# A change to a kernel

A Trainium2 kernel in Tile. Each change is traced through the code before it is run; then its result is given, and at the end why.

## The inputs

From the reference program:

~~~python
D_MODEL = 1024
BATCH = 1
SEQ = 512
DEPTH = 2
CHUNK = 64
Q_BLOCK = 128
NORM_EPS = 1e-6
CONV_K = 4
D_FF = 2816
N_MEM = 256
SSD_HEADS = 8
SSD_HEAD_DIM = 64
SSD_WIDTH = SSD_HEADS * SSD_HEAD_DIM
SSD_GROUPS = 2
SSD_STATE = 64
SSD_CONV_DIM = SSD_WIDTH + 2 * SSD_GROUPS * SSD_STATE
SSD_IN = SSD_WIDTH + SSD_CONV_DIM + SSD_HEADS
MLA_HEADS = 4
MLA_Q_LORA = 256
MLA_KV_LORA = 128
MLA_NOPE = 64
MLA_ROPE = 32
MLA_V = 64
MLA_WIDTH = MLA_HEADS * MLA_V
MLA_IN = MLA_Q_LORA + MLA_KV_LORA + MLA_ROPE
ROPE_THETA = 10000.0
GDN_HEADS = 4
GDN_DK = 64
GDN_DV = 64
GDN_QK_WIDTH = GDN_HEADS * GDN_DK
GDN_WIDTH = GDN_HEADS * GDN_DV
GDN_CONV_DIM = 2 * GDN_QK_WIDTH + GDN_WIDTH
GDN_IN = GDN_CONV_DIM + GDN_WIDTH + 2 * GDN_HEADS
D_MIX = SSD_WIDTH + MLA_WIDTH + GDN_WIDTH
IN_COLS = SSD_IN + MLA_IN + GDN_IN
XA_HEADS = 4
XA_HEAD_DIM = D_MODEL // XA_HEADS
N_NORMS = 9
FFN1_PRE = 0
FFN1_POST = 1
MIX_PRE = 2
MIX_POST = 3
MEM_NORM = 4
XA_PRE = 5
XA_POST = 6
FFN2_PRE = 7
~~~

The reference program's inputs, by name, type and shape:

~~~text
x: float32 [1, 512, 1024]
mem: float32 [1, 256, 1024]
positions: int32 [1, 512]
norm_g: float32 [2, 9, 1024]
ffn_w_up: float32 [2, 2, 1024, 5632]
ffn_w_down: float32 [2, 2, 2816, 1024]
w_in: float32 [2, 1024, 2736]
ssd_conv_w: float32 [2, 4, 768]
ssd_conv_b: float32 [2, 768]
ssd_dt_bias: float32 [2, 8]
ssd_a_log: float32 [2, 8]
ssd_d: float32 [2, 8]
ssd_norm_g: float32 [2, 512]
mla_q_norm_g: float32 [2, 256]
mla_w_uq: float32 [2, 256, 384]
mla_kv_norm_g: float32 [2, 128]
mla_w_ukv: float32 [2, 128, 512]
gdn_conv_w: float32 [2, 4, 768]
gdn_dt_bias: float32 [2, 4]
gdn_a_log: float32 [2, 4]
gdn_norm_g: float32 [2, 64]
w_out: float32 [2, 1024, 1024]
xa_w_q: float32 [2, 1024, 1024]
xa_w_kv: float32 [2, 1024, 2048]
xa_w_o: float32 [2, 1024, 1024]
~~~

## The kernel

This version passes the check below. Parts that the changes do not touch are left out, as marked.

~~~python
from contextlib import ExitStack
import numpy as np
import concourse.bass as bass
import concourse.tile as tile
from concourse import mybir
from concourse._compat import with_exitstack
F32 = mybir.dt.float32
F32R = mybir.dt.float32r
I32 = mybir.dt.int32
AF = mybir.ActivationFunctionType
ALU = mybir.AluOpType
AX = mybir.AxisListType
PSUM = bass.MemoryType.PSUM
P = 128
D = 1024
S = 512
NT = S // P
KD = D // P
FF = 2816
NF = FF // P
NM = 256
EPS = 1e-6
C_Z = 0
C_XBC = 512
C_DT = 1280
C_MLA = 1288
C_GDN = 1704
C_GZ = 2472
XA_SCALE = 256 ** -0.5
MLA_SCALE = 96 ** -0.5
NEG = -1.0e30
def bc(ap, axis, n):
    a = ap.unsqueeze(axis)
    shape = list(a.shape)
    shape[axis] = n
    return a.to_broadcast(shape)
def flat(ap):
    return ap.rearrange("p a b -> p (a b)")
def hf(ap, f):
    return ap.rearrange("p (j f) n -> p f j n", f=2)[:, f]
OUT_ORDER = [6, 7, 0, 1, 2, 3, 4, 5]
LAG = 80.0
class Clock:
    def __init__(self):
        self.t = dict.fromkeys("TVSG", 0.0)
        self.stream = None
    def op(self, e, cost):
        s = self.stream
        if s is None:
            self.t[e] += cost
            return
        start = self.t[e] if s.last == e else max(self.t[e], s.t + LAG)
        self.t[e] = start + cost
        s.t, s.last = max(s.t, start + cost), e
def free_size(ap):
    n = 1
    for d in ap.shape[1:]:
        n *= d
    return n
class Engine:
    def __init__(self, clock, key, eng):
        self.clock, self.key, self.eng = clock, key, eng
        self.table = None
    def __getattr__(self, name):
        f = getattr(self.eng, name)
        def call(*args, **kw):
            self.clock.op(self.key, self.cost(name, args, kw))
            return f(*args, **kw)
        return call
    def cost(self, name, args, kw):
        out = kw["out"] if "out" in kw else args[0]
        n = free_size(out)
        if self.key == "T":
            if name == "transpose":
                return 107.0
            m, k = free_size(args[1]), free_size(args[2])
            return max(0.83 * m, 0.417 * k) if args[1].dtype == F32R else 1.667 * max(m, k)
        if self.key == "V":
            src = kw.get("in_", kw.get("in0", args[1] if len(args) > 1 else None))
            n = max(n, free_size(src)) if hasattr(src, "shape") else n
            fast = name in ("tensor_copy", "tensor_scalar")
            return 75.0 + n * (0.55 if fast else 1.04)
        if self.key == "S":
            load = kw["func"] in (AF.Exp, AF.Silu) and kw["func"] != self.table
            if load:
                self.table = kw["func"]
            return 190.0 + 1280.0 * load + 0.83 * n + (93.0 if kw.get("accum_out") is not None else 0.0)
        if name == "dma_start":
            return 100.0
        if kw.get("op") == ALU.pow:
            return 300.0 + 165.0 * n
        return 180.0 + n * (2.1 if name == "tensor_tensor" else 1.1)
class Event:
    def __init__(self):
        self.t = None
class Stream:
    def __init__(self, gen, prio):
        self.gen, self.prio = gen, prio
        self.t, self.last, self.next = 0.0, None, "T"
        self.wait = None
        self.done = Event()
class Trunk:
    def __init__(self, ctx, tc, a):
        self.tc, self.nc, self.a = tc, tc.nc, a
        self.last = {}
        self.clock = Clock()
        self.T, self.V, self.SC, self.G = (Engine(self.clock, k, e) for k, e in (
            ("T", self.nc.tensor), ("V", self.nc.vector), ("S", self.nc.scalar), ("G", self.nc.gpsimd)))
        E = ctx.enter_context
        self.const = E(tc.tile_pool(name="const", bufs=1))
        self.main = E(tc.tile_pool(name="main", bufs=1))
        self.wp = E(tc.tile_pool(name="wp", bufs=1))
        self.gp = E(tc.tile_pool(name="gp", bufs=2))
        self.tmp = E(tc.tile_pool(name="tmp", bufs=1))
        self.st = E(tc.tile_pool(name="st", bufs=4))
        self.cur = E(tc.tile_pool(name="pa", bufs=4, space=PSUM))
        self.alt = E(tc.tile_pool(name="pb", bufs=4, space=PSUM))
        self.dr = E(tc.tile_pool(name="dr", bufs=1, space=bass.MemoryType.DRAM))
        self.h = [self.main.tile([P, D], F32, name=f"h{t}") for t in range(NT)]
        self.xhi = self.main.tile([P, KD, S], F32R, name="xhi")
        self.xlo = self.main.tile([P, KD, S], F32R, name="xlo")
    def sel(self, out, in_, pattern, base, mult, op):
        self.nc.gpsimd.affine_select(out=out, in_=in_, pattern=pattern, base=base,
                                     channel_multiplier=mult, compare_op=op, fill=0.0)
    def setup_early(self):
        nc, c = self.nc, self.const
        self.ones = c.tile([P, P], F32, name="ones")
        nc.gpsimd.memset(self.ones, 1.0)
        self.ident = c.tile([P, P], F32, name="ident")
        self.sel(self.ident, self.ones, [[-1, P]], 0, 1, ALU.is_equal)
        self.mhalf = c.tile([P, 1], F32, name="mhalf")
        nc.gpsimd.memset(self.mhalf, -0.5)
    def setup(self):
        nc, c = self.nc, self.const
        ones = self.ones
        self.tri = c.tile([P, P], F32, name="tri")
        self.sel(self.tri, ones, [[1, P]], 0, -1, ALU.is_ge)
        self.strict_r = c.tile([P, P], F32R, name="strict_r")
        self.sel(self.strict_r, ones, [[-1, P]], 0, 1, ALU.is_gt)
        self.strict = self.strict_r.bitcast(F32)
        m = c.tile([P, 8, 16], F32, name="bmask")
# ... lines 142 to 145 left out
        m = c.tile([P, 8, 16], F32, name="nmask")
# ... lines 147 to 150 left out
        for w in (16, 32):
            nb = P // (2 * w)
            m = c.tile([P, P], F32, name=f"off{w}")
# ... lines 154 to 161 left out
    def params(self):
        nc, c, a = self.nc, self.const, self.a
        L = 2
        rows = c.tile([P, P], F32, name="prow")
        r = 0
        self.pcol = {}
        def put(key, ap):
            nonlocal r
            n = ap.shape[0]
            nc.gpsimd.dma_start(out=rows[r:r + n, :], in_=ap)
            self.pcol[key] = r
            r += n
        for l in range(L):
# ... lines 175 to 179 left out
        self.pc = c.tile([P, r], F32, name="pc")
# ... lines 181 to 183 left out
        def bcast(*parts):
            t = c.tile([P, L, sum(n for _, n in parts)], F32, name="b_" + parts[0][0])
            o = 0
            for name, n in parts:
                nc.gpsimd.dma_start(out=t[:, :, o:o + n], in_=bc(a[name], 0, P))
                o += n
            return t
# ... lines 191 to 195 left out
        nc.vector.tensor_scalar(out=self.nega, in0=self.nega, scalar1=-1.0, scalar2=None, op0=ALU.mult)
    def pcv(self, key, l, j):
        k = self.pcol[(key, l)] + j
        return self.pc[:, k:k + 1]
    def rope(self):
        nc, c = self.nc, self.const
        with self.tc.tile_pool(name="rp", bufs=1) as rp:
            posi = rp.tile([P, NT], I32, name="posi")
            nc.gpsimd.dma_start(out=posi, in_=self.a["positions"].rearrange("b (t p) -> p (b t)", p=P))
            pos = rp.tile([P, NT], F32, name="pos")
            nc.vector.tensor_copy(pos, posi)
            inv = (np.float32(1.0) / (np.float32(10000.0) ** (np.arange(0, 32, 2, dtype=np.float32) / np.float32(32)))).astype(np.float32)
            ang = rp.tile([P, NT, 16], F32, name="ang")
            for j in range(16):
                nc.vector.tensor_scalar(out=ang[:, :, j], in0=pos, scalar1=float(inv[j]), scalar2=None, op0=ALU.mult)
            MAGIC = 1.5 * 2.0 ** 23
            k = rp.tile([P, NT, 16], F32, name="kk")
            kh = rp.tile([P, NT, 16], F32, name="kh")
# ... lines 214 to 226 left out
            PI = float(np.float32(np.pi))
            PI = PI if PI <= np.pi else float(np.nextafter(np.float32(PI), np.float32(0)))
            cc = rp.tile([P, NT, 16], F32, name="cc")
            wrap = rp.tile([P, NT, 16], F32, name="wrap")
# ... lines 231 to 233 left out
            for t in (ang, cc):
                ts(out=t, in0=t, scalar1=PI, scalar2=-PI, op0=ALU.min, op1=ALU.max)
            self.cos = c.tile([P, NT, 2, 16], F32, name="cos")
            self.sin = c.tile([P, NT, 2, 16], F32, name="sin")
# ... lines 238 to 240 left out
    def A(self, name="A"):
        return self.cur.tile([P, S], F32, name=name, tag="ps")
    def B(self, name="B"):
        return self.alt.tile([P, S], F32, name=name, tag="ps")
    def split(self, hi, lo, src):
        return [self.SC.activation(out=hi, in_=src, func=AF.Copy),
                self.V.tensor_tensor(out=lo, in0=src, in1=hi.bitcast(F32), op=ALU.subtract)]
    def in_order(self, key, ins):
        prev = self.last.get(key)
        if prev is not None:
            self.tc.add_manual_dep(ins.ins, prev.ins.name,
                                   mybir.DependencyInfo(mybir.DependencyClass.NoSync, mybir.DependencyReason.DATA),
                                   reason="in_order")
        self.last[key] = ins
    def raw(self, w, k0, nk, *cols):
        if len(cols) == 2 and isinstance(cols[0], int):
            cols = (cols,)
        n = sum(c[1] for c in cols)
        t = self.wp.tile([P, 1024], F32, name="wraw", tag="wraw", bufs=4)
        v = t[:, :nk * n].rearrange("p (k c) -> p k c", k=nk)
        o = 0
        for c0, m in cols:
            d = self.nc.sync.dma_start(out=v[:, :, o:o + m], in_=w[k0 * P:(k0 + nk) * P, c0:c0 + m].rearrange("(k p) c -> p k c", p=P))
            self.in_order("wd", d)
            o += m
        return v
    def parts(self, raw):
        nk, n = raw.shape[1:]
        m = nk * n
        hi = self.wp.tile([P, 1024], F32R, name="whi", tag="whi", bufs=3)[:, :m].rearrange("p (k c) -> p k c", k=nk)
        lo = self.wp.tile([P, 1024], F32R, name="wlo", tag="wlo", bufs=3)[:, :m].rearrange("p (k c) -> p k c", k=nk)
        sh, sl = self.split(flat(hi), flat(lo), flat(raw))
        self.in_order("wh", sh)
        self.in_order("wl", sl)
        return hi, lo
    def unit(self, *args):
        return self.parts(self.raw(*args))
    def gain(self, i, g):
        t = self.gp.tile([P, D], F32, name="gt", tag="gt")
        self.nc.gpsimd.dma_start(out=t, in_=bc(self.a["norm_g"][i, g], 0, P))
        return t
    def rstd(self, ss, n, c=1.0):
        G = self.G
        k = ss.shape[1]
        G.tensor_scalar(out=ss, in0=ss, scalar1=1.0 / (n * c * c), scalar2=EPS / (c * c), op0=ALU.mult, op1=ALU.add)
        G.tensor_tensor(out=ss, in0=ss, in1=self.mhalf.to_broadcast([P, k]) if k > 1 else self.mhalf, op=ALU.pow)
    def pre(self, src, g, hi, lo, t, bank=None):
        nc = self.nc
        ss = self.st.tile([P, 1], F32, name="ss1", tag="ss1")
        xn = self.tmp.tile([P, D], F32, name="xn", tag="xn")
        nc.scalar.activation(out=xn, in_=src, func=AF.Square, accum_out=ss)
        self.rstd(ss, D)
        nc.vector.scalar_tensor_tensor(out=xn, in0=src, scalar=ss, in1=g, op0=ALU.mult, op1=ALU.mult)
        for q in range(2):
            ps = (bank or self.A)("tp").rearrange("p (j n) -> p j n", j=4)
# ... lines 296 to 300 left out
    def post(self, t, ps, g, c):
        nc = self.nc
        ss2 = self.st.tile([P, 2], F32, name="ss2", tag="ss2")
        ss = self.st.tile([P, 1], F32, name="ss3", tag="ss3")
        y = self.tmp.tile([P, D], F32, name="y", tag="y")
        for q in range(2):
            nc.scalar.activation(out=y[:, q * 512:(q + 1) * 512], in_=ps[q], func=AF.Square, accum_out=ss2[:, q:q + 1])
        nc.gpsimd.tensor_tensor(out=ss, in0=ss2[:, 0:1], in1=ss2[:, 1:2], op=ALU.add)
        self.rstd(ss, D, c)
        for q in range(2):
            sl = slice(q * 512, (q + 1) * 512)
            nc.vector.scalar_tensor_tensor(out=y[:, sl], in0=ps[q], scalar=ss, in1=g[:, sl], op0=ALU.mult, op1=ALU.mult)
            nc.vector.tensor_tensor(out=self.h[t][:, sl], in0=self.h[t][:, sl], in1=y[:, sl], op=ALU.add)
    def mm3(self, out, w, k, x, first, last):
        mm = self.T.matmul
        mm(out, w[0][:, k], x[0], start=first, stop=False)
        mm(out, w[0][:, k], x[1], start=False, stop=False)
        mm(out, w[1][:, k], x[0], start=False, stop=last)
    def mm3x(self, outs, x, w, k, first, last):
        mm = self.T.matmul
        n = w[0].shape[-1] // len(outs)
        for a, b, f, e in ((0, 0, first, False), (0, 1, False, False), (1, 0, False, last)):
            for q, o in enumerate(outs):
                mm(o, x[a], w[b][:, k, q * n:(q + 1) * n], start=f, stop=e)
    def chan(self, ps, w, c0, c1, hi=None, lo=None):
        hi = self.xhi if hi is None else hi
        lo = self.xlo if lo is None else lo
        for k in range(KD):
            self.mm3(ps[:, c0:c1], w, k, (hi[:, k, c0:c1], lo[:, k, c0:c1]), k == 0, k == KD - 1)
    def chans(self, units, sink, nj):
        held = []
# ... lines 332 to 360 left out
    def down(self, x, w, nk, gpost, c, gpre, begun=None):
        order = list(range(nk))
        banks = (self.B, self.A)
        if begun is not None:
            first, order, units = begun
            units = [units[i] for i in sorted(units)[-3:]]
            banks = (self.A, self.B)
        for half in range(2):
            ts = (2 * half, 2 * half + 1)
            bank = banks[half]
            tail = []
            if half:
                order = order[::-1]
                tail = order[-3:]
            if begun is not None and not half:
                ps, todo = first, []
            else:
                ps, todo = {t: [bank("dn") for _ in range(2)] for t in ts}, order
            for i, k in enumerate(todo):
                u = units.pop(0) if begun is not None and units else self.unit(w, k, 1, 0, D)
                if k in tail:
                    tail[tail.index(k)] = (i, k, u)
# ... lines 383 to 385 left out
            for t in ts:
                for i, k, u in tail:
                    self.mm3x(ps[t], x(k, t), u, 0, i == 0, i == nk - 1)
                if half:
                    self.post(t, ps[t], gpost, c)
                    if gpre is not None:
                        self.pre(self.h[t], gpre, self.xhi, self.xlo, t, bank)
            if not half:
                for t in ts:
                    self.post(t, ps[t], gpost, c)
                if gpre is not None:
                    for t in ts:
                        self.pre(self.h[t], gpre, self.xhi, self.xlo, t, bank)
            if gpre is None:
                self.finish(ts)
        if begun is None:
            self.cur, self.alt = self.alt, self.cur
    def finish(self, ts):
        for t in ts:
            self.nc.sync.dma_start(out=self.a["out"][0, t * P:(t + 1) * P, :], in_=self.h[t])
    def ffn(self, l, j, gpost, gnext):
        nc, tc = self.nc, self.tc
        wup, wdown = self.a["ffn_w_up"][l, j], self.a["ffn_w_down"][l, j]
        with tc.tile_pool(name="ffn", bufs=1, reuse_waits="tile") as pool:
            hid = []
            gate = []
            def sink(i, ps):
                if i % 2 == 0:
                    gate.append(ps)
                    return
                sg = pool.tile([P, S], F32, name="sg", tag="sg", bufs=1)
                hh = pool.tile([P, S], F32, name="hh", tag="hh", bufs=2)
                nc.scalar.activation(out=sg, in_=gate.pop(), func=AF.Silu)
                nc.vector.tensor_tensor(out=hh, in0=sg, in1=ps, op=ALU.mult)
                t = pool.tile([P, 2, S], F32R, name=f"hid{i // 2}")
                self.split(t[:, 0], t[:, 1], hh)
                hid.append(t)
# ... lines 423 to 425 left out
    def mixer(self, l, gains):
        nc, tc, a = self.nc, self.tc, self.a
        self.l, self.w = l, a["w_in"][l]
        self.hd = self.dr.tile([NT, P, D], F32, name=f"hd{l}")
        for t in range(NT):
            nc.sync.dma_start(out=self.hd[t], in_=self.h[t])
        self.zs = [self.h[t][:, 0:512] for t in range(NT)]
        self.zg = [self.h[t][:, 512:768] for t in range(NT)]
        self.wTs = [self.h[t][:, 768:1024].rearrange("p (j n) -> p j n", j=2) for t in range(NT)]
        with tc.tile_pool(name="mx", bufs=1, reuse_waits="tile") as mx:
            self.mx = mx
            ET = mybir.EngineType
            with tc.manual_schedule(engines={ET.PE, ET.DVE, ET.Activation, ET.Pool}):
                weave = Weave(self)
                weave.run()
            for t in range(NT):
                nc.sync.dma_start(out=self.h[t], in_=self.hd[t])
            gpost, gnext = self.gain(*gains[0]), self.gain(*gains[1]) if gains[1] else None
            self.down(lambda k, t: (self.xhi[:, k, t * P:(t + 1) * P], self.xlo[:, k, t * P:(t + 1) * P]),
                      a["w_out"][l], KD, gpost, 1.0, gnext, (self.out_ps, OUT_ORDER, weave.u))
    def cross(self, l, gpost, gnext):
        nc, tc, a = self.nc, self.tc, self.a
        V, G, SC, T = nc.vector, nc.gpsimd, nc.scalar, nc.tensor
        with tc.tile_pool(name="xa", bufs=1, reuse_waits="tile") as xa:
            oT = xa.tile([P, 2, KD, S], F32R, name="oT")
            kT = xa.tile([P, KD, NM], F32, name="xkT")
            vt = xa.tile([P, 2, D], F32, name="xvt")
            with tc.tile_pool(name="xm", bufs=1, reuse_waits="tile") as xm:
                gm = xm.tile([P, D], F32, name="gm")
                G.dma_start(out=gm, in_=bc(a["norm_g"][l, 4], 0, P))
                mhi = xm.tile([P, KD, NM], F32R, name="mhi")
                mlo = xm.tile([P, KD, NM], F32R, name="mlo")
                for i in range(2):
                    mt = xm.tile([P, D], F32, name="mt", tag="mt", bufs=1)
# ... lines 460 to 477 left out
            with tc.tile_pool(name="xh", bufs=1, reuse_waits="tile") as xh:
                qts = {}
                def sink(i, ps):
                    h, m = divmod(i, 2)
                    if m == 0:
                        qts[h] = xh.tile([P, 2, S], F32, name="xq", tag="xq", bufs=2)
                    SC.activation(out=qts[h][:, m], in_=ps, func=AF.Copy)
                    if m == 1:
                        self.xhead(xh, h, qts[h], kT, vt, oT)
# ... lines 487 to 489 left out
    def xhead(self, xh, h, qT, kT, vt, oT):
        nc = self.nc
        V, G, SC, T = nc.vector, nc.gpsimd, nc.scalar, nc.tensor
        pr = xh.tile([P, NT, NM], F32, name="xp", tag="xp", bufs=2)
        su = xh.tile([P, NT], F32, name="xsu", tag="xsu", bufs=2)
        mx = xh.tile([P, NT], F32, name="xmx", tag="xmx", bufs=2)
        for q in range(2):
            ps = self.B("xs").rearrange("p (t n) -> p t n", t=2)
            for i in range(2):
                t = 2 * q + i
                for m in range(2):
                    T.matmul(ps[:, i], qT[:, m, t * P:(t + 1) * P], kT[:, 2 * h + m], start=(m == 0), stop=(m == 1))
            V.tensor_reduce(out=mx[:, 2 * q:2 * q + 2], in_=ps, axis=AX.X, op=ALU.max)
            G.tensor_scalar(out=mx[:, 2 * q:2 * q + 2], in0=mx[:, 2 * q:2 * q + 2], scalar1=-XA_SCALE, scalar2=0.0, op0=ALU.mult, op1=ALU.add)
            for i in range(2):
                t = 2 * q + i
                SC.activation(out=pr[:, t], in_=ps[:, i], func=AF.Exp, scale=XA_SCALE, bias=mx[:, t:t + 1], accum_out=su[:, t:t + 1])
            V.reciprocal(out=su[:, 2 * q:2 * q + 2], in_=su[:, 2 * q:2 * q + 2])
            for i in range(2):
                t = 2 * q + i
                V.tensor_scalar(out=pr[:, t], in0=pr[:, t], scalar1=su[:, t:t + 1], scalar2=None, op0=ALU.mult)
        pT = xh.tile([P, 2, S], F32, name="xpT", tag="xpT", bufs=2)
# ... lines 512 to 524 left out
    def run(self):
        self.setup_early()
        g = self.gain(0, 0)
        for t in range(NT):
            self.nc.sync.dma_start(out=self.h[t], in_=self.a["x"][0, t * P:(t + 1) * P, :])
            self.pre(self.h[t], g, self.xhi, self.xlo, t)
        self.setup()
        for l in range(2):
            self.ffn(l, 0, self.gain(l, 1), self.gain(l, 2))
            self.mixer(l, ((l, 3), (l, 5)))
            self.cross(l, self.gain(l, 6), self.gain(l, 7))
            self.ffn(l, 1, self.gain(l, 8), self.gain(1, 0) if l == 0 else None)
class Weave:
    def __init__(self, trunk):
        self.k = k = trunk
        self.T, self.V, self.S, self.G = k.T, k.V, k.SC, k.G
        self.streams = []
        self.ev = {}
        self.room = {"cur": 4, "b": 4, "w": 3, "t1": 6, "t2": 4, "sr": 2, "pair": 5, "yv": 2, "xdt": 2, "o": 2,
                     "prep": 2, "cv": 4, "am": 4}
        self.pairs = [0, 1, 2, 3, 4]
        self.yvs = [0, 1]
        self.free_banks = [0] * 4
        self.lent = {}
        self.claim = True
        self.u = {}
    def spawn(self, gen, prio):
        s = Stream(gen, prio)
        cur = self.k.clock.stream
        s.t = cur.t if cur is not None else 0.0
        self.streams.append(s)
        return s.done
    def event(self, name):
        return self.ev.setdefault(name, Event())
    def fire(self, name):
        self.event(name).t = self.k.clock.stream.t
    def delay(self, t):
        self.k.clock.stream.t += t
    def free(self, **kw):
        for k, n in kw.items():
            self.room[k] += n
    def ready(self, s):
        w = s.wait
        if isinstance(w, Event):
            return w.t is not None
        return w is None or all(self.room[k] >= n for k, n in w.items())
    def start(self, s):
        clock = self.k.clock
        t = max(s.t, s.wait.t) if isinstance(s.wait, Event) else s.t
        e = s.next
        return t if e is None else max(clock.t[e], t if s.last == e else t + LAG)
    def run(self):
        clock = self.k.clock
        base = max(clock.t.values())
        for e in clock.t:
            clock.t[e] = base
        self.begin()
        for s in self.streams:
            s.t = base
        while self.streams:
            best = None
            for s in sorted(self.streams, key=lambda s: s.prio):
                if self.ready(s):
                    t = self.start(s)
                    if best is None or t < best[0] - 1.0:
                        best = (t, s)
            assert best is not None, [(s.gen.__name__, s.wait) for s in self.streams]
            s = best[1]
            if isinstance(s.wait, Event):
                s.t, s.last = max(s.t, s.wait.t), None
            elif s.wait is not None:
                for k, n in s.wait.items():
                    self.room[k] -= n
            s.wait = s.next = None
            clock.stream = s
            try:
                y = next(s.gen)
                if isinstance(y, str):
                    s.next = y
                else:
                    s.wait = self.event(y) if isinstance(y, tuple) else y
            except StopIteration:
                self.streams.remove(s)
                s.done.t = s.t
            clock.stream = None
    def t1(self, name, shape=None):
        return self.k.mx.tile(shape or [P, 4, 64], F32, name=name, tag="t1", bufs=6)
    def t2(self, name, shape=None):
        return self.k.mx.tile(shape or [P, 4, P], F32, name=name, tag="t2", bufs=4)
    def pair(self):
        i = self.pairs.pop()
        if i == 4:
            t = self.k.tmp.tile([P, 2, 4, P], F32, name="xn", tag="xn")
        else:
            t = self.k.mx.tile([P, 2, 4, P], F32, name=f"pair{i}")
        return i, t[:, 0], t[:, 1]
    def unpair(self, *ids):
        self.pairs.extend(ids)
        self.free(pair=len(ids))
    def bank(self, name):
        i = self.free_banks.pop()
        ps = (self.k.A if i else self.k.B)(name)
        self.lent[id(ps)] = (i, ps)
        return ps
    def drop(self, *banks):
        for ps in banks:
            i, _ = self.lent.pop(id(ps))
            self.put(i)
    def put(self, i):
        if i and self.claim:
            self.free(cur=1)
        else:
            self.free_banks.append(i)
            self.free(b=1)
    def reclaim(self):
        self.claim = True
        while 1 in self.free_banks:
            self.free_banks.remove(1)
            self.room["b"] -= 1
            self.free(cur=1)
    def split(self, hi, lo, src):
        yield "S"
        self.S.activation(out=hi, in_=src, func=AF.Copy)
        yield "V"
        self.V.tensor_tensor(out=lo, in0=src, in1=hi.bitcast(F32), op=ALU.subtract)
    def rstd(self, ss, n):
        yield "G"
        self.k.rstd(ss, n)
    def seg(self, hl, t, h0, out):
# ... lines 654 to 656 left out
        for i, (e, E) in enumerate((("V", self.V), ("G", self.G))):
            r = k.mx.tile([P, 4, P], F32R, name="sr", tag="sr", bufs=2)
            yield e
            E.tensor_tensor(out=r, in0=bc(k.tri, 1, 4), in1=bc(hl[:, i, t, h0:h0 + 4].bitcast(F32), 2, P), op=ALU.mult)
            yield "T"
            self.T.matmul(ps, k.strict_r, flat(r), start=(i == 0), stop=(i == 1))
        self.free(sr=2)
        yield "S"
        self.S.activation(out=flat(out), in_=ps, func=AF.Exp)
        self.drop(ps)
    def conv(self, y, ps, key, m, bias):
        k, l = self.k, self.k.l
        yield "S"
        self.S.activation(out=y, in_=ps, func=AF.Copy, scale=k.pcv(key, l, 18 + m))
        yield "V"
        for i in range(1, 4):
            self.V.scalar_tensor_tensor(out=y[:, i:], in0=ps[:, :S - i], scalar=k.pcv(key, l, (3 - i) * 6 + m),
                                        in1=y[:, i:], op0=ALU.mult, op1=ALU.add)
        self.put(1)
        yield "S"
        self.S.activation(out=y, in_=y, func=AF.Silu, **({"bias": bias} if bias is not None else {}))
    def begin(self):
        k = self.k
        mx = k.mx
        k.gd = mx.tile([P, NT, 16], F32, name="gd")
        k.yvs = k.tmp.tile([P, 2, 8, 64], F32, name="y", tag="y")
        k.qkv = [mx.tile([P, 12, 64], F32, name=f"qkv{t}") for t in range(NT)]
        k.ss8 = [mx.tile([P, 8], F32, name=f"ss8_{t}") for t in range(NT)]
        k.qdT = mx.tile([P, 2, S], F32, name="qdT")
        k.BC = [mx.tile([P, S], F32, name=f"BC{i}") for i in range(2)]
        k.cx, k.cv, k.Am, k.QK, k.ut, k.kTs, k.cq = {}, {}, {}, {}, {}, {}, []
        k.scr1 = k.dr.tile([NT, P, 4, 16], F32, name=f"scr1_{k.l}")
        k.scr2 = k.dr.tile([2, 2, 64, 256], F32, name=f"scr2_{k.l}")
# ... lines 690 to 694 left out
        for h in range(2):
            self.spawn(self.solve(h), 4 + 0.1 * h)
        for t in range(NT):
            self.spawn(self.inverse(t), 3 + 0.1 * t)
# ... lines 699 to 703 left out
    def feed(self):
# ... lines 705 to 713 left out
        for i in range(len(todo)):
            if i == n:
                yield ("cq",)
            while len(raws) < min(len(todo), i + (4 if i < n - 4 else 2)):
                if len(raws) == n:
                    k.wq = k.wp.tile([P, 1024], F32, name="wraw", tag="wraw", bufs=4)[:, :768].rearrange("p (k c) -> p k c", k=2)
# ... lines 720 to 727 left out
        k, T = self.k, self.T
        def chan(ps, u, c0, c1):
            for kk in range(KD):
                if kk % 2 == 0:
                    yield "T"
                k.mm3(ps[:, c0:c1], u, kk, (k.xhi[:, kk, c0:c1], k.xlo[:, kk, c0:c1]), kk == 0, kk == KD - 1)
# ... lines 734 to 748 left out
        held = []
# ... lines 750 to 796 left out
    def gconv(self, i, ps):
        k, T, V, SC = self.k, self.T, self.V, self.S
        yield {"cv": 1}
        k.cv[i] = k.mx.tile([P, S], F32, name="cv", tag="cv", bufs=4)
# ... lines 801 to 823 left out
        self.free(cv=2)
    def gz(self, ps):
        k, V, G, SC = self.k, self.V, self.G, self.S
# ... lines 827 to 838 left out
    def gates(self):
        k, T, V, SC = self.k, self.T, self.V, self.S
        mx, l = k.mx, k.l
        yield ("gates",)
        beta = mx.tile([P, NT, 4], F32, name="beta")
        x1, z, s, q, p = (mx.tile([P, NT, 12], F32, name="sp" + c) for c in "xzsqp")
# ... lines 845 to 859 left out
        V.scalar_tensor_tensor(out=p, in0=p, scalar=1.0, in1=s, op0=ALU.add, op1=ALU.mult)
        V.tensor_scalar(out=x1, in0=x1, scalar1=0.0, scalar2=None, op0=ALU.max)
        V.scalar_tensor_tensor(out=p, in0=p, scalar=2.0, in1=x1, op0=ALU.mult, op1=ALU.add)
        V.tensor_tensor(out=q, in0=p, in1=bc(k.nega[:, l, :], 1, NT), op=ALU.mult)
# ... lines 864 to 867 left out
        for i, w in enumerate((k.tri, k.strict, k.ones)):
            T.matmul(ps[:, i * m:(i + 1) * m], w, flat(q), start=True, stop=True)
        e = mx.tile([P, 3, NT, 12], F32, name="ed")
        hl = mx.tile([P, 2, NT, 12], F32R, name="hl")
# ... lines 872 to 879 left out
        fac = mx.tile([P, NT, 8], F32, name="fac")
        gdec = mx.tile([P, NT, 2], F32, name="gdec")
        k.sdec = mx.tile([P, NT, 4], F32, name="sdec")
# ... lines 883 to 893 left out
    def gtile(self, t):
        k, T, V, G, SC = self.k, self.T, self.V, self.G, self.S
        mx = k.mx
# ... lines 897 to 900 left out
        G.tensor_scalar(out=rn[:, 0:4], in0=rn[:, 0:4], scalar1=64.0, scalar2=64 * EPS, op0=ALU.mult, op1=ALU.add)
        G.tensor_scalar(out=rn[:, 4:8], in0=rn[:, 4:8], scalar1=1.0, scalar2=EPS, op0=ALU.mult, op1=ALU.add)
        G.tensor_tensor(out=rn, in0=rn, in1=k.mhalf.to_broadcast([P, 8]), op=ALU.pow)
        yield "V"
        V.tensor_tensor(out=x[:, 0:8], in0=x[:, 0:8], in1=bc(rn, 2, 64), op=ALU.mult)
        yield ("dec",)
        yield {"t1": 3, "t2": 2, "am": 1}
        beta, fac, ge = k.beta, k.fac, k.ed
        E = self.t2("E")
        yield from self.seg(k.hl, t, 0, E)
        yield "G"
        G.tensor_tensor(out=E, in0=E, in1=bc(k.tri, 1, 4), op=ALU.mult)
# ... lines 913 to 919 left out
        yield "T"
        for ps, o, src in ((p1, 0, flat(x[:, 4:8])), (p2, 256, flat(x[:, 0:4])), (p2, 0, flat(kb)), (p1, 256, flat(qd))):
            for j in range(2):
                T.transpose(ps[:, o + j * P:o + j * P + P], src[:, j * P:(j + 1) * P], k.ident)
        yield "S"
        SC.activation(out=flat(kT), in_=p1[:, 0:256], func=AF.Copy)
        SC.activation(out=rT.rearrange("p j x n -> p x j n"), in_=p2.rearrange("p (x j n) -> p x j n", x=2, j=2), func=AF.Copy)
        SC.activation(out=k.qdT[:, :, t * P:(t + 1) * P], in_=p1[:, 256:512].rearrange("p (j n) -> p j n", j=2), func=AF.Copy)
        self.drop(p1, p2)
        self.free(t1=2)
        A = k.Am[t] = mx.tile([P, 4, P], F32, name="Am", tag="Am", bufs=4)
        Q = k.QK[t] = mx.tile([P, 4, P], F32, name="QK", tag="QK", bufs=4)
        for f in range(2):
# ... lines 933 to 936 left out
            for j in range(2):
                T.matmul(ps[:, j], kT[64 * f:64 * f + 64, j, :], rT[64 * f:64 * f + 64, j], start=True, stop=True)
            yield "V"
            V.tensor_tensor(out=hf(A, f), in0=ps[:, :, 0], in1=hf(E, f), op=ALU.mult)
            V.tensor_tensor(out=hf(Q, f), in0=ps[:, :, 1], in1=hf(E, f), op=ALU.mult)
            self.drop(pk)
        self.free(t1=1, t2=1)
        dm = self.t2("dm", [P, 4, 8, 16])
        d16 = mx.tile([P, 4, 16], F32, name="d16", tag="d16", bufs=1)
        yield "V"
        V.tensor_tensor(out=dm, in0=A.rearrange("p h (b j) -> p h b j", b=8), in1=bc(k.nmask, 1, 4), op=ALU.mult)
        V.tensor_reduce(out=d16, in_=dm.rearrange("p h b j -> p h j b"), axis=AX.X, op=ALU.add)
        yield "G"
        G.dma_start(out=k.scr1[t], in_=d16)
        self.free(t2=1)
        G.tensor_tensor(out=x[:, 0:4], in0=x[:, 4:8], in1=bc(fac[:, t, 4:8], 2, 64), op=ALU.mult)
        G.tensor_tensor(out=x[:, 4:8], in0=x[:, 4:8], in1=bc(ge[:, 1, t, 0:4], 2, 64), op=ALU.mult)
        self.fire(("d16", t))
        yield ("qkv", 2, t)
        yield "G"
        G.tensor_tensor(out=x[:, 8:12], in0=x[:, 8:12], in1=bc(beta[:, t], 2, 64), op=ALU.mult)
    def solve(self, half):
        k, V, G = self.k, self.V, self.G
        mx = k.mx
        yield ("d16", 2 * half)
        yield ("d16", 2 * half + 1)
        yield {"t1": 1}
        Bn = mx.tile([64, 16, 16], F32, name="Bn", tag="Bn", bufs=1)
        U0 = mx.tile([64, 16, 16], F32, name="U0", tag="U0", bufs=1)
        p0 = flat(self.t1("p0")[0:64]).rearrange("p (i j) -> p i j", j=16)
        pr = p0[:, 0:15]
        yield "G"
        for h in range(4):
            G.dma_start(out=Bn[16 * h:16 * h + 16],
                        in_=k.scr1[2 * half:2 * half + 2, :, h, :].rearrange("t (b i) j -> (t b) i j", i=16))
        k.sel(U0, k.ones[0:64, 0:1].unsqueeze(2).to_broadcast([64, 16, 16]), [[1, 16], [-1, 16]], 0, 0, ALU.is_equal)
        self.delay(2500.0)
        for i in range(14, -1, -1):
            n = 15 - i
            yield "V"
            V.tensor_tensor(out=pr[:, :n, :n], in0=U0[:, i + 1:, i + 1:], in1=bc(Bn[:, i, i + 1:], 2, n), op=ALU.mult)
            yield "V"
            V.tensor_reduce(out=U0[:, i, i + 1:], in_=pr[:, :n, :n].rearrange("p k j -> p j k"), axis=AX.X, op=ALU.add)
        yield "V"
        V.tensor_copy(p0, U0.rearrange("p i j -> p j i"))
        ut = mx.tile([P, 2, 8, 16], F32, name="ut", tag="ut", bufs=2)
        yield "G"
        for x in range(2):
            G.dma_start(out=k.scr2[half, x], in_=flat((U0, p0)[x]))
        for x in range(2):
            G.dma_start(out=ut[:, x], in_=k.scr2[half, x].rearrange("(g b) (i j) -> (b i) g j", b=8, j=16))
        self.free(t1=1)
        self.delay(5000.0)
        k.ut[half] = ut
        self.fire(("ut", half))
    def inverse(self, t):
        k, T, V, G, SC = self.k, self.T, self.V, self.G, self.S
        yield ("ut", t // 2)
        yield {"pair": 2}
        A, x = k.Am[t], k.qkv[t]
# ... lines 997 to 999 left out
        G.tensor_tensor(out=Ao, in0=A, in1=bc(k.offm[16], 1, 4), op=ALU.mult)
        yield "V"
        for i, dst in ((1, Tm), (0, U)):
            src = k.ut[t // 2][:, i].rearrange("p (h t) j -> p t h j", h=4)[:, t % 2]
            V.tensor_tensor(out=dst.rearrange("p h (b j) -> p h b j", b=8), in0=bc(src, 2, 8),
                            in1=bc(k.bmask, 1, 4), op=ALU.mult)
        v4 = lambda ps: ps.rearrange("p (h n) -> p h n", h=4)
        for wd in (16, 32):
# ... lines 1008 to 1010 left out
            for h in range(4):
                T.matmul(v4(py)[:, h], Ao[:, h], Tm[:, h], start=True, stop=True)
            yield "S"
            SC.activation(out=flat(Y), in_=py, func=AF.Copy)
            self.drop(py)
            if wd == 16:
# ... lines 1017 to 1023 left out
            for h in range(4):
                T.matmul(pt[sl, h, sl], U[sl, h, sl], Y[sl, h, sl], start=True, stop=True)
            for h in range(4):
                T.matmul(pu[:, h], Y[:, h], U[:, h], start=True, stop=True)
            yield "V"
            V.tensor_tensor(out=Tm[sl, :, sl], in0=Tm[sl, :, sl], in1=pt[sl, :, sl], op=ALU.subtract)
# ... lines 1030 to 1032 left out
        py = self.bank("iy")
        yield "T"
        for h in range(4):
            T.matmul(v4(py)[64:128, h, 0:64], A[0:64, h, 64:128], Tm[0:64, h, 0:64], start=True, stop=True)
        self.free(am=1)
        yield "S"
        SC.activation(out=Y[64:128, :, 0:64], in_=v4(py)[64:128, :, 0:64], func=AF.Copy)
# ... lines 1040 to 1043 left out
        for h in range(4):
            T.matmul(v4(pu)[0:64, h, 0:64], Y[64:128, h, 0:64], U[64:128, h, 64:128], start=True, stop=True)
        yield "S"
        SC.activation(out=U[0:64, :, 64:128], in_=v4(pu)[0:64, :, 0:64], func=AF.Copy, scale=-1.0)
# ... lines 1048 to 1051 left out
        for h in range(4):
            T.matmul(pv[:, h * 64:(h + 1) * 64], U[:, h], x[:, 8 + h, :], start=True, stop=True)
        for h in range(4):
            j, f = divmod(h, 2)
            T.matmul(pw[64 * f:64 * f + 64, j * P:(j + 1) * P], x[:, h, :], U[:, h], start=True, stop=True)
        yield "S"
        SC.activation(out=flat(x[:, 8:12]), in_=pv[:, :256], func=AF.Copy)
        SC.activation(out=k.wTs[t], in_=pw[:, :256].rearrange("p (j n) -> p j n", j=2), func=AF.Copy, scale=-1.0)
        self.drop(pv, pw)
        self.unpair(i1, i2)
        self.fire(("uw", t))
    def rec(self):
        k, T, V, G, SC = self.k, self.T, self.V, self.G, self.S
        St = None
        for t in range(NT):
            yield ("uw", t)
            x, wT = k.qkv[t], k.wTs[t]
            if t:
# ... lines 1070 to 1072 left out
                for f in range(2):
                    for j in range(2):
                        T.matmul(bk[f][:, j * 64:j * 64 + 64], wT[64 * f:64 * f + 64, j, :], St[64 * f:64 * f + 64, j, :], start=True, stop=True)
                yield "V"
                for f in range(2):
# ... lines 1078 to 1081 left out
            if t < NT - 1:
# ... lines 1083 to 1085 left out
                for h in range(4):
                    j, f = divmod(h, 2)
                    T.matmul(ps[64 * f:64 * f + 64, j * 64:j * 64 + 64], x[:, 4 + h, :], x[:, 8 + h, :], start=True, stop=True)
                Sn = k.mx.tile([P, 2, 64], F32, name="Sg", tag="Sg", bufs=3)
                yield "V"
# ... lines 1091 to 1098 left out
    def gout(self, t, St):
        k, T, V, G, SC = self.k, self.T, self.V, self.G, self.S
        mx = k.mx
# ... lines 1102 to 1104 left out
        o = mx.tile([P, 4, 64], F32, name="o", tag="o", bufs=2)
# ... lines 1106 to 1120 left out
        rn = mx.tile([P, 4], F32, name="orn", tag="orn", bufs=2)
# ... lines 1122 to 1124 left out
        self.free(t1=1)
# ... lines 1126 to 1135 left out
        self.free(o=1)
# ... lines 1137 to 1140 left out
    def sconv(self, i, ps):
        k = self.k
        if i < 4:
            yield {"cv": 1}
        y = k.mx.tile([P, S], F32, name="cv", tag="cv", bufs=4) if i < 4 else k.BC[i - 4]
        yield from self.conv(y, ps, "scw", i, k.pcv("scb", k.l, i))
        k.cx[i] = y
        self.fire(("xs", i))
    def sz(self, ps):
        k, SC = self.k, self.S
        for t in range(NT):
            yield "S"
            SC.activation(out=k.zs[t], in_=ps[t], func=AF.Silu)
            self.put(1)
            self.fire(("z", t))
    def ssd(self, t):
        k, T, V, G, SC = self.k, self.T, self.V, self.G, self.S
        mx, l, BC = k.mx, k.l, k.BC
# ... lines 1159 to 1170 left out
        xdt = mx.tile([P, 8, 64], F32, name="xdt", tag="xdt", bufs=2)
# ... lines 1172 to 1193 left out
        self.free(t1=1)
        yield {"b": 1}
        pb = self.bank("py")
        py = pb.rearrange("p (h d) -> p h d", d=64)
# ... lines 1198 to 1205 left out
        if t < NT - 1:
# ... lines 1207 to 1212 left out
            Bt = mx.tile([P, P], F32, name="Bt", tag="Bt", bufs=1)
# ... lines 1214 to 1224 left out
            Hn = mx.tile([P, 4, 64], F32, name="Hn", tag="Hn", bufs=3)
# ... lines 1226 to 1238 left out
        self.free(xdt=1)
# ... lines 1240 to 1257 left out
        ss = mx.tile([P, 2], F32, name="sss", tag="sss", bufs=2)
# ... lines 1259 to 1263 left out
        self.free(t1=2)
# ... lines 1265 to 1278 left out
        self.free(yv=1)
        self.fire(("sy", t))
    def mproj(self, ps):
        k, V, G, SC = self.k, self.V, self.G, self.S
        mx = k.mx
        yield {"w": 1}
        for t in range(NT):
            if t % 2 == 0:
                c2 = k.wp.tile([P, 1024], F32, name="cq", tag=("whi", "wlo")[t // 2], bufs=3)
                k.cq += [c2[:, 0:416], c2[:, 416:832]]
            cq, p = k.cq[t], ps[t]
            ss = mx.tile([P, 2], F32, name="mss", tag="mss", bufs=4)
# ... lines 1291 to 1297 left out
        k, V, G, SC = self.k, self.V, self.G, self.S
        cq = k.cq[t]
        yield "G"
        G.tensor_scalar(out=ss[:, 0:1], in0=ss[:, 0:1], scalar1=0.5, scalar2=0.0, op0=ALU.mult, op1=ALU.add)
# ... lines 1302 to 1309 left out
    def mla(self):
        k, nc, a = self.k, self.k.nc, self.k.a
        gt = k.gp.tile([P, D], F32, name="gt", tag="gt")
        k.sng, k.wkv = gt[:, 0:512], gt[:, 512:1024]
        nc.sync.dma_start(out=k.sng, in_=bc(a["ssd_norm_g"][k.l], 0, P))
        nc.sync.dma_start(out=k.wkv, in_=a["mla_w_ukv"][k.l])
        k.vt = k.gp.tile([P, D], F32, name="gt", tag="gt").rearrange("p (t h d) -> p t h d", t=NT, h=4)
        yield ("proj",)
        for t in range(NT):
            self.spawn(self.prep(t), 30 + t)
    def prep(self, t):
        k, T, V, G, SC = self.k, self.T, self.V, self.G, self.S
        mx, l = k.mx, k.l
# ... lines 1323 to 1344 left out
        T.matmul(pk, cT[2], k.wkv, start=True, stop=True)
# ... lines 1346 to 1349 left out
        R = self.t1("R", [P, 5, 2, 16])
# ... lines 1351 to 1368 left out
        self.free(t1=3)
# ... lines 1370 to 1377 left out
        kT = k.kTs[t] = mx.tile([P, 4, P], F32, name="mkT", tag="Am", bufs=4)[0:96]
# ... lines 1379 to 1383 left out
        self.free(t2=2)
# ... lines 1385 to 1390 left out
        self.free(prep=1, t2=1)
    def head(self, t, h, qT):
        k, T, V, G, SC = self.k, self.T, self.V, self.G, self.S
        mx = k.mx
# ... lines 1395 to 1405 left out
        mx1 = mx.tile([P, 1], F32, name="mx1", tag="mx1", bufs=8)
        su = mx.tile([P, 1], F32, name="su", tag="su", bufs=8)
# ... lines 1408 to 1439 left out
_INS = ['x', 'mem', 'positions', 'norm_g', 'ffn_w_up', 'ffn_w_down', 'w_in', 'ssd_conv_w', 'ssd_conv_b',
# ... lines 1441 to 1443 left out
_OUTS = [((1, 512, 1024), 'float32')]
@with_exitstack
def trunk_kernel(ctx: ExitStack, tc: tile.TileContext, *aps):
    a = dict(zip(_INS + ["out"], aps))
    Trunk(ctx, tc, a).run()
def kernel(**inputs):
# ... lines 1450 to 1455 left out
    arrays, args = {}, []
    for name in _INS:
        arr = _np.ascontiguousarray(inputs[name])
        arrays[f"in_{name}_dram"] = arr
        args.append(nc.dram_tensor(f"in_{name}_dram", arr.shape, _mybir.dt.from_np(arr.dtype), kind="ExternalInput").ap())
    for i, (shape, dtype) in enumerate(_OUTS):
        dt = _mybir.dt.from_np(_np.dtype(dtype))
        args.append(nc.dram_tensor(f"out_{i}_dram", shape, dt, kind="ExternalOutput").ap())
# ... lines 1464 to 1469 left out
~~~

## The check

Each version is built for the chip and then run in the instruction-level simulator with its race detector on. The run must end, and the outputs must be finite and agree with the reference within bounds. A version can fail by a data race, a semaphore race, a deadlock, NaN or inf, wrong values, a read of memory that it has not written, or a refusal by the build. The simulator fills memory that was never written with NaN and refuses most reads of bytes that still belong to an earlier tile. Tile gives a tile its slot at its first write; tiles of one tag take their slots in the order in which the code first writes them, while other ready work may be reordered; a deadlock over slots is found when the kernel is built. The race detector takes semaphore waits and drains, with what follows from them, as order. Queue order serves between TensorE's matmuls and transposes, except in the row-tile case below; on another engine it does not order a compute instruction's write after an earlier compute instruction's read, whatever the distance. It also counts as data races, when nothing orders them, two engines on one PSUM bank and 32-partition quadrant, reads included; two matmuls from different row tiles of one tiling mode into one bank and quadrant; and two Pool instructions in which different Q7 cores both read or both write the same 16 partitions, the cores being counted from each operand's start partition. A wait on an engine's compute instruction covers its earlier compute instructions. Most reads of SBUF or PSUM bytes last written under another tensor's name are refused, padding included.

## Change 1, to the kernel above

~~~diff
--- before.py
+++ after.py
@@ -39,7 +39,8 @@
 def hf(ap, f):
     return ap.rearrange("p (j f) n -> p f j n", f=2)[:, f]
 OUT_ORDER = [6, 7, 0, 1, 2, 3, 4, 5]
-LAG = 80.0
+LAG = {"TT": 60.0, "TV": 200.0, "TS": 200.0, "TG": 220.0, "VT": 230.0, "VV": 130.0, "VS": 200.0, "VG": 160.0,
+       "ST": 250.0, "SV": 150.0, "SS": 180.0, "SG": 180.0, "GT": 230.0, "GV": 100.0, "GS": 200.0, "GG": 100.0}
 class Clock:
     def __init__(self):
         self.t = dict.fromkeys("TVSG", 0.0)
@@ -49,9 +50,11 @@
         if s is None:
             self.t[e] += cost
             return
-        start = self.t[e] if s.last == e else max(self.t[e], s.t + LAG)
-        self.t[e] = start + cost
-        s.t, s.last = max(s.t, start + cost), e
+        start = self.t[e]
+        if s.fresh:
+            start, s.fresh = s.start(e, start), False
+        self.t[e] = s.t = start + cost
+        s.last = e
 def free_size(ap):
     n = 1
     for d in ap.shape[1:]:
@@ -73,36 +76,36 @@
         if self.key == "T":
             if name == "transpose":
                 return 107.0
-            m, k = free_size(args[1]), free_size(args[2])
-            return max(0.83 * m, 0.417 * k) if args[1].dtype == F32R else 1.667 * max(m, k)
+            return 0.417 * max(n, 256) if args[1].dtype == F32R else 1.667 * n
         if self.key == "V":
             src = kw.get("in_", kw.get("in0", args[1] if len(args) > 1 else None))
             n = max(n, free_size(src)) if hasattr(src, "shape") else n
-            fast = name in ("tensor_copy", "tensor_scalar")
-            return 75.0 + n * (0.55 if fast else 1.04)
+            fast = name in ("tensor_copy", "tensor_scalar") and src.space != PSUM
+            return 60.0 + n * (0.52 if fast else 1.06)
         if self.key == "S":
             load = kw["func"] in (AF.Exp, AF.Silu) and kw["func"] != self.table
             if load:
                 self.table = kw["func"]
-            return 190.0 + 1280.0 * load + 0.83 * n + (93.0 if kw.get("accum_out") is not None else 0.0)
-        if name == "dma_start":
-            return 100.0
+            return 55.0 + 1280.0 * load + 0.83 * n + (190.0 if kw.get("accum_out") is not None else 0.0)
         if kw.get("op") == ALU.pow:
             return 300.0 + 165.0 * n
-        return 180.0 + n * (2.1 if name == "tensor_tensor" else 1.1)
+        return 60.0 + n * (1.9 if name == "tensor_tensor" else 1.1)
 class Event:
     def __init__(self):
         self.t = None
 class Stream:
     def __init__(self, gen, prio):
         self.gen, self.prio = gen, prio
-        self.t, self.last, self.next = 0.0, None, "T"
+        self.t, self.last, self.next, self.fresh = 0.0, None, None, True
         self.wait = None
         self.done = Event()
+    def start(self, e, free):
+        return max(free, self.t + (LAG[self.last + e] if self.last else 250.0))
 class Trunk:
     def __init__(self, ctx, tc, a):
         self.tc, self.nc, self.a = tc, tc.nc, a
         self.last = {}
+        self.manual = False
         self.clock = Clock()
         self.T, self.V, self.SC, self.G = (Engine(self.clock, k, e) for k, e in (
             ("T", self.nc.tensor), ("V", self.nc.vector), ("S", self.nc.scalar), ("G", self.nc.gpsimd)))
@@ -246,6 +249,9 @@
         return [self.SC.activation(out=hi, in_=src, func=AF.Copy),
                 self.V.tensor_tensor(out=lo, in0=src, in1=hi.bitcast(F32), op=ALU.subtract)]
     def in_order(self, key, ins):
+        if self.manual:
+            self.last[key] = None
+            return
         prev = self.last.get(key)
         if prev is not None:
             self.tc.add_manual_dep(ins.ins, prev.ins.name,
@@ -435,9 +441,11 @@
         with tc.tile_pool(name="mx", bufs=1, reuse_waits="tile") as mx:
             self.mx = mx
             ET = mybir.EngineType
-            with tc.manual_schedule(engines={ET.PE, ET.DVE, ET.Activation, ET.Pool}):
+            with tc.manual_schedule(engines={ET.PE, ET.DVE, ET.Activation, ET.Pool, ET.SP}):
+                self.manual = True
                 weave = Weave(self)
                 weave.run()
+                self.manual = False
             for t in range(NT):
                 nc.sync.dma_start(out=self.h[t], in_=self.hd[t])
             gpost, gnext = self.gain(*gains[0]), self.gain(*gains[1]) if gains[1] else None
@@ -541,7 +549,7 @@
         self.streams = []
         self.ev = {}
         self.room = {"cur": 4, "b": 4, "w": 3, "t1": 6, "t2": 4, "sr": 2, "pair": 5, "yv": 2, "xdt": 2, "o": 2,
-                     "prep": 2, "cv": 4, "am": 4}
+                     "prep": 2, "cv": 4, "am": 4, "solve": 1}
         self.pairs = [0, 1, 2, 3, 4]
         self.yvs = [0, 1]
         self.free_banks = [0] * 4
@@ -569,10 +577,10 @@
             return w.t is not None
         return w is None or all(self.room[k] >= n for k, n in w.items())
     def start(self, s):
-        clock = self.k.clock
-        t = max(s.t, s.wait.t) if isinstance(s.wait, Event) else s.t
         e = s.next
-        return t if e is None else max(clock.t[e], t if s.last == e else t + LAG)
+        if e is None:
+            return max(s.t, s.wait.t) if isinstance(s.wait, Event) else s.t
+        return s.start(e, self.k.clock.t[e])
     def run(self):
         clock = self.k.clock
         base = max(clock.t.values())
@@ -591,11 +599,12 @@
             assert best is not None, [(s.gen.__name__, s.wait) for s in self.streams]
             s = best[1]
             if isinstance(s.wait, Event):
-                s.t, s.last = max(s.t, s.wait.t), None
+                if s.wait.t > s.t:
+                    s.t, s.last = s.wait.t, None
             elif s.wait is not None:
                 for k, n in s.wait.items():
                     self.room[k] -= n
-            s.wait = s.next = None
+            s.wait, s.next, s.fresh = None, None, True
             clock.stream = s
             try:
                 y = next(s.gen)
@@ -947,7 +956,7 @@
         V.tensor_tensor(out=dm, in0=A.rearrange("p h (b j) -> p h b j", b=8), in1=bc(k.nmask, 1, 4), op=ALU.mult)
         V.tensor_reduce(out=d16, in_=dm.rearrange("p h b j -> p h j b"), axis=AX.X, op=ALU.add)
         yield "G"
-        G.dma_start(out=k.scr1[t], in_=d16)
+        k.nc.sync.dma_start(out=k.scr1[t], in_=d16)
         self.free(t2=1)
         G.tensor_tensor(out=x[:, 0:4], in0=x[:, 4:8], in1=bc(fac[:, t, 4:8], 2, 64), op=ALU.mult)
         G.tensor_tensor(out=x[:, 4:8], in0=x[:, 4:8], in1=bc(ge[:, 1, t, 0:4], 2, 64), op=ALU.mult)
@@ -960,14 +969,14 @@
         mx = k.mx
         yield ("d16", 2 * half)
         yield ("d16", 2 * half + 1)
-        yield {"t1": 1}
+        yield {"t1": 1, "solve": 1}
         Bn = mx.tile([64, 16, 16], F32, name="Bn", tag="Bn", bufs=1)
         U0 = mx.tile([64, 16, 16], F32, name="U0", tag="U0", bufs=1)
         p0 = flat(self.t1("p0")[0:64]).rearrange("p (i j) -> p i j", j=16)
         pr = p0[:, 0:15]
         yield "G"
         for h in range(4):
-            G.dma_start(out=Bn[16 * h:16 * h + 16],
+            k.nc.sync.dma_start(out=Bn[16 * h:16 * h + 16],
                         in_=k.scr1[2 * half:2 * half + 2, :, h, :].rearrange("t (b i) j -> (t b) i j", i=16))
         k.sel(U0, k.ones[0:64, 0:1].unsqueeze(2).to_broadcast([64, 16, 16]), [[1, 16], [-1, 16]], 0, 0, ALU.is_equal)
         self.delay(2500.0)
@@ -982,10 +991,10 @@
         ut = mx.tile([P, 2, 8, 16], F32, name="ut", tag="ut", bufs=2)
         yield "G"
         for x in range(2):
-            G.dma_start(out=k.scr2[half, x], in_=flat((U0, p0)[x]))
+            k.nc.sync.dma_start(out=k.scr2[half, x], in_=flat((U0, p0)[x]))
         for x in range(2):
-            G.dma_start(out=ut[:, x], in_=k.scr2[half, x].rearrange("(g b) (i j) -> (b i) g j", b=8, j=16))
-        self.free(t1=1)
+            k.nc.sync.dma_start(out=ut[:, x], in_=k.scr2[half, x].rearrange("(g b) (i j) -> (b i) g j", b=8, j=16))
+        self.free(t1=1, solve=1)
         self.delay(5000.0)
         k.ut[half] = ut
         self.fire(("ut", half))
~~~

### Trace

1. The diff, hunk by hunk.
   - `LAG` becomes a dict with 16 two-letter keys. It is model data and touches no buffer.
   - `Clock.op` uses `s.fresh` and `s.start`. It alters only modelled time, and so the order in which the streams are traced.
   - `Engine.cost` gets new constants, reads `src.space`, and loses its `dma_start` branch.
   - `Stream` starts with `next=None`, `fresh=True`, and gets a `start` method. `Trunk.manual` is added.
   - `in_order` adds no edge while `manual` is set, and forgets its last instruction.
   - `manual_schedule` also covers `ET.SP`, so SP keeps traced order within the weave.
   - `room` gains `"solve": 1`. `Weave.start` and `run` adopt the new fields.
   - `gtile` and `solve` issue the `scr1`, `Bn`, `scr2` and `ut` DMAs from SP instead of Pool. `solve` takes and frees the new room.

2. Does the Python still run? The keys TT, TV, TS, TG, VT, VV, VS, VG, ST, SV, SS, SG, GT, GV, GS, GG cover every pair of T, V, S, G. `self.last` is None or one of those letters, and None takes 250.0. In the T branch, `n` is set above by `n = free_size(out)`. The `src.space` test is reached only after `name in ("tensor_copy", "tensor_scalar")`, where a source exists: `in0=` or `args[1]`, as in `V.tensor_copy(p0, U0.rearrange(...))`. Whether each such object carries `.space` is builder behaviour that no printed line shows; memory space is described as part of an operand's tensor. A DMA still sent through `Engine` would fall to `60.0 + n * 1.1`, which is harmless.

3. Can the stream loop stall or read a stale field? The first pick has `next` None and `wait` None: `ready` is true and `start` returns `s.t`, which is `base`. After a `yield "V"`, `s.next` is "V" and `s.start("V", clock.t["V"])` is used. After an event, `s.last` is set to None only when the event came later than `s.t`. On resume `fresh` is True, and the first operation clears it. Operations before `begin` ends have `clock.stream` None and take the early return. This closes.

4. Do the moved DMAs stay legal on SP? `scr1[t]` is `[128,4,16]` F32 and `d16` has the same shape. For `Bn`, the source slice `scr1[2h:2h+2,:,h,:]` has t step 8192 and b step 16 × 64 = 1024; 8 × 1024 = 8192, so `(t b)` merges. For `ut`, `(b i)` has b step 256 and i step 16, with 16 × 16 = 256, so it merges; g has step 2048. Each has partitions in dim 0 on the SBUF side. All are F32 to F32 without transpose or accumulation, and the Trainium skill puts casts and accumulates on the GpSimd queue alone. The `ut` load has 128 × 8 runs of 64 bytes over 16 engines, about 64 each, far below 65,535. Closed.

5. Is DRAM order kept? The `scr1` write and `Bn` read now share one SP queue, and the skill says that two DMAs on one queue are not ordered for a read after a write. `scr1` and `scr2` come from `k.dr.tile(...)`, so Tile tracks their accesses and puts a completion wait before the read. The streams also trace in that order: `self.fire(("d16", t))` follows the write, and `solve` yields both events first. The same holds for `scr2` to `ut`. No race follows.

6. `Bn` and `U0` have one buffer each. Could `solve(1)` claim them while `solve(0)` still has readers to trace? With fixed queues this could block V. The new `yield {"t1": 1, "solve": 1}` admits one solve. For i=14, n=1; for i=7, n=8; for i=0, n=15. Then come the transpose copy and two `scr2` stores, the last readers of `U0` and `p0`, traced before `self.free(t1=1, solve=1)`. So every slot wait points backwards in the trace. The holder needs no further room, so it always finishes. Closed.

7. Can weight DMAs on the ordered SP queue block themselves? `raw` uses four `wraw` slots. The printed loop fetches up to i + 4. At i=0, raws 0 to 3 fill four slots; at i=1, raw 4 needs raw 0's slot, consumed by `parts` in trip 0; in a middle trip raw i+3 needs raw i−1. Near the end the lookahead drops to 2, so `wq` plus two raws occupy three slots. The consuming lines are partly left out in `feed`. For its slot, an SP DMA traced at that point waits on earlier splits. A `Bn` load ahead of it waits on `scr1`, itself earlier. The delay costs time only.

8. The `d16` tile has `bufs=1` and no room. After the reduce, `yield "G"` comes before the SP store. Could another `gtile` write `d16` in between? `{"t1": 3, "t2": 2, "am": 1}` against t1 of 6 and t2 of 4 admits two, so yes. Then the second reduce on V waits for the first store on SP. For a cycle, SP would also need a DMA between them that waits, directly or through another engine, for V work traced behind that second reduce: a weight DMA waiting for its split, or a `scr2` store waiting for `solve`'s V work. The second dm and reduce take about 2 × (60 + 512 × 1.06) = 1,205 ns of V, while the first store's stream can resume 160 ns after its reduce unless the modelled Pool is busy. A cycle thus needs Pool to be over a microsecond behind, and in that window V work plus an SP DMA that waits for it, such as a split plus a raw fetch. It is possible in form; nothing printed shows it happening.

9. Does dropping the `in_order` edges matter? Within the region Activation, V and SP hold traced order, so the edges are redundant for `wd`, `wh` and `wl`. On leaving, `self.last[key]` is None, so the first DMA of `down` has no edge to the weave. Tags are still first written in code order, and slots wait on releases. `self.manual = False` follows `weave.run()`, so layer 2 and the FFNs order again.

10. Does the new trace order break room limits elsewhere? `cur`, `b`, `w`, `cv`, `am` and `pair` are counted before use on any order, for instance `yield {"pair": 2}` and `self.unpair(i1, i2)`. Small uncounted tags such as `Sg`, `Bt`, `orn` and `sss` are partly in left-out lines of `rec`, `ssd` and `gout`. `mla` loads `sng` and `wkv` into a `gt` slot whose previous readers are in the FFN, earlier than the region.

11. Arithmetic is unchanged, so values should agree if the build ends. The remaining hazard is a slot cycle found at build, from the `d16` window of step 8 or an uncounted tag under the new order. The riskiest new access is the `Bn` load on SP into a single slot, closed by `yield {"t1": 1, "solve": 1}` and the tracked `scr1` tile. A pass is forecast, with deadlock as the main alternative.

Verdict before the run: it passes the check (chance of passing: 73 in 100).

### Result

The version passed the check.

## Why change 1 passed

A near version deadlocked:

~~~text
DeadlockException: Deadlock detected!
Tile U0_3973 (needed by I-3983, InstTensorScalarAffineSelect from kernel.py::126) is waiting for a slot of tag 'U0' (without tag= or offset=, a tile's tag is its name) of pool 'mx' (bufs=1); all of that tag's slots are held by U0_3836.
Tile Bn_3972 (needed by I-3979, InstDMACopy from kernel.py::979) is waiting for a slot of tag 'Bn' (without tag= or offset=, a tile's tag is its name) of pool 'mx' (bufs=1); all of that tag's slots are held by Bn_3835.
If the tiles on a line above must be live at the same time, raise bufs= for their tag or give some of them another tag.
  line 1473, in kernel: with _tile.TileContext(nc) as tc:
~~~

From that version to this one:

~~~diff
--- before.py
+++ after.py
@@ -550,5 +550,5 @@
         self.ev = {}
         self.room = {"cur": 4, "b": 4, "w": 3, "t1": 6, "t2": 4, "sr": 2, "pair": 5, "yv": 2, "xdt": 2, "o": 2,
-                     "prep": 2, "cv": 4, "am": 4}
+                     "prep": 2, "cv": 4, "am": 4, "solve": 1}
         self.pairs = [0, 1, 2, 3, 4]
         self.yvs = [0, 1]
@@ -970,5 +970,5 @@
         yield ("d16", 2 * half)
         yield ("d16", 2 * half + 1)
-        yield {"t1": 1}
+        yield {"t1": 1, "solve": 1}
         Bn = mx.tile([64, 16, 16], F32, name="Bn", tag="Bn", bufs=1)
         U0 = mx.tile([64, 16, 16], F32, name="U0", tag="U0", bufs=1)
@@ -995,5 +995,5 @@
         for x in range(2):
             k.nc.sync.dma_start(out=ut[:, x], in_=k.scr2[half, x].rearrange("(g b) (i j) -> (b i) g j", b=8, j=16))
-        self.free(t1=1)
+        self.free(t1=1, solve=1)
         self.delay(5000.0)
         k.ut[half] = ut
~~~

The riskiest place is `solve`. `Bn` and `U0` each have `bufs=1`, and two solve streams are spawned. With Pool and now SP (`ET.SP`) held to traced order, a second solve traced before the first has finished with those tiles makes its first writes wait at the head of their queues.

The near version took only `yield {"t1": 1}`, and t1 has room 6, so both solves could be inside at once. Its message shows this: `U0_3973`, needed by an `InstTensorScalarAffineSelect` (the `k.sel(U0, ...)` on Pool), waits for `U0_3836`; `Bn_3972`, needed by an `InstDMACopy`, waits for `Bn_3835`. `Bn` is read only by the loop's `V.tensor_tensor`, so a held `Bn_3835` means that such a V instruction of the first solve had not issued. `U0` is also written by `V.tensor_reduce`, and read by `V.tensor_copy` and by one of the `scr2` stores on SP. What held that V instruction back is not printed; V work of the second solve, which needs the new tiles, would do so if traced ahead of it. The first solve's `scr2` store of `U0` comes after its V work, so `U0` is not released either.

The line that prevents it is `yield {"t1": 1, "solve": 1}` with room `"solve": 1`, given back by `self.free(t1=1, solve=1)` after the `scr2` stores. Every reader of the old `Bn` and `U0` is then traced before the new tiles' first writes, so the slot waits point backwards. The rule comes from the code (`bufs=1`, the fixed engine order) and the message; no skill page is needed.

On a chip. No chip run of this version is shown, and a pass in the simulator leaves that open.

The trace in hindsight. The forecast was right. Step 6 decided it: it named the single slots and the room that admits one solve, and the near version's message confirms the hazard. It placed the block on V ("this could block V"); the message names Pool's `InstTensorScalarAffineSelect` and the `Bn` DMA as the instructions that wait for slots, and the held `Bn_3835`, whose only readers are on V, agrees with the step.

Step 4's strides recount: 8 × 1024 = 8192, 16 × 16 = 256. Step 8's 1,205 ns recounts as 2 × 602.7.

Steps 7 and 10 rested on left-out lines of `feed`, `rec`, `ssd` and `gout`; step 2 left `.space` to the builder. The pass settles `.space` and, for this traced order only, the `d16` window of step 8 and the uncounted tags.

To carry over. When a change alters the traced order or puts another queue under it, check each `bufs=1` tag that two interleaved streams share: a counted room held from the first write until the last reader has been traced keeps the slot wait pointing backwards. Without one, as for `d16`, it depends on the order traced.
